# A change to a kernel

A Trainium2 kernel in raw Bass. Each change is traced through the code before it is run; then its result is given, and at the end why.

## The inputs

From the reference program:

~~~python
D_MODEL = 1024
BATCH = 1
SEQ = 512
DEPTH = 1
HEAD_DIM = 64
D_ATTN = D_MODEL // 2
D_RWKV = D_MODEL - D_ATTN
N_Q_HEADS = D_ATTN // HEAD_DIM
N_KV_HEADS = max(1, N_Q_HEADS // 4)
Q_PER_KV = N_Q_HEADS // N_KV_HEADS
D_KV = N_KV_HEADS * HEAD_DIM
WINDOW = 128
BLOCK = 128
N_BUCKETS = 32
MAX_DISTANCE = 128
N_RWKV_HEADS = D_RWKV // HEAD_DIM
LORA_DECAY = 64
LORA_ICLR = 64
LORA_GATE = 128
RWKV_COLS = 3 * D_RWKV + LORA_DECAY + LORA_ICLR + LORA_GATE
RWKV_SPLITS = (D_RWKV, 2 * D_RWKV, 3 * D_RWKV, 3 * D_RWKV + LORA_DECAY, 3 * D_RWKV + LORA_DECAY + LORA_ICLR)
D_IN = D_ATTN + 2 * D_KV + RWKV_COLS
D_FF = 4 * D_MODEL
CONV_WIDTH = 3
NORM_EPS = 1e-6
GN_EPS = 64e-5
NEG_INF = -1e30
DEPTH_2 = 2
ROT_DIM = HEAD_DIM // 4
ROPE_THETA = 500000.0
Q_BLOCK = 128
EPS = 1e-6
FOX_HEADS = D_MODEL // (2 * HEAD_DIM)
FOX_WIDTH = FOX_HEADS * HEAD_DIM
FOX_FGATE_BIAS = 3.0
DIFF_V_DIM = 2 * HEAD_DIM
DIFF_HEADS = D_MODEL // (2 * DIFF_V_DIM)
DSA_NOPE = HEAD_DIM - ROT_DIM
def setup_inputs(seed=0):
    out = dict(first_inputs(seed))
    for name, value in second_inputs(seed + 1).items():
        if name != "x":
            out[name + "_2"] = value
    return out
def setup_inputs(seed=0):
    import zlib
    import numpy as np
    out = dict(_drawn_inputs(seed))
    spreads = {}
    factors = {'norm_mix_post': 2.691,
     'norm_ffn_pre': 2.943,
     'norm_ffn_post': 3.988,
     'sinks': 4.297,
     'ln_x_g': 3.039,
     'attn_norm_2': 3.798,
     'ffn_norm_2': 4.288,
     'final_norm_2': 2.848,
     'ev_fgate_b_2': 5.496,
     'ev_lambda_q1_2': 3.653,
     'ev_lambda_k1_2': 2.684,
     'ev_subln_2': 7.25,
     'od_kv_norm_2': 8.0,
     'ffn_conv_b_2': 4.213}
    for name, (base, spread) in spreads.items():
        noise = np.random.default_rng([zlib.crc32(name.encode()), seed]).standard_normal(out[name].shape)
        drawn = base * np.exp(spread * noise) if base else spread * noise
        out[name] = __import__('jax').numpy.asarray(drawn.astype(out[name].dtype))
    for name, factor in factors.items():
        out[name] = (out[name] * factor).astype(out[name].dtype)
    return out
~~~

## The kernel

This version passes the check below. Parts that the changes do not touch are left out, as marked.

~~~python
from contextlib import ExitStack, contextmanager
import math
import numpy as np
import concourse.bass as bass
from concourse import mybir
ALU = mybir.AluOpType
ACT = mybir.ActivationFunctionType
AX = mybir.AxisListType
F32 = mybir.dt.float32
F32R = mybir.dt.float32r
P = 128
D = 1024
KD = D // P
S = 512
NT = S // P
HD = 64
NH = 8
# ... lines 18 to 24 left out
BUCKETS, WINDOW = 32, 128
RLEN = 384
EPS = 1e-6
# ... lines 28 to 30 left out
CST = {}
# ... lines 32 to 44 left out
def constants():
    c = np.zeros((P, CST_W), np.float32)
    def put(name, a):
        lo, hi = CST[name]
        c[:a.shape[0], lo:hi] = a
    i = np.arange(P)
    row, col = i[:, None], i[None, :]
# ... lines 52 to 73 left out
    hot = np.zeros((BUCKETS + 1, RLEN), np.float32)
# ... lines 75 to 86 left out
    def by(self, ins):
        ins.then_inc(self.h, 1)
        self.n += 1
        return ins
# ... lines 91 to 100 left out
def _program(nc, a, out, whole):
# ... lines 102 to 106 left out
    def sig(name, kept=False):
        names[0] += 1
        h = clear.pop() if clear and not kept else whole.enter_context(nc.semaphore(f"{name}_{names[0]}"))
        if not kept:
            here.append(h)
        return Signal(h)
# ... lines 113 to 126 left out
    banks = whole.enter_context(nc.psum_tensor("banks", [P, 8, 512], F32))
    bank = [banks[:, i, :] for i in range(8)]
    scratch = nc.dram_tensor("scratch", (NH, RLEN), F32, kind="Internal").ap()
    xT = sb(whole, "xT", [P, KD, S])
    cst = sb(whole, "cst", [P, 3 * P])
    ident, ones, pair = (cst[:, i * P:(i + 1) * P] for i in range(3))
    cosT, sinT = sb(whole, "cosT", [P, S]), sb(whole, "sinT", [P, S])
    NROW = 116
    pcol = sb(whole, "pcol", [P, NROW])
# ... lines 136 to 140 left out
        feed["hi"], feed["lo"] = (sb(feed["scope"], n, [P, KD, S], F32R, "right") for n in ("xhi", "xlo"))
        feed["acc"], feed["rs"] = (sb(feed["scope"], n, [P, S], F32, "right")[:, :] for n in ("acc", "rs"))
    def close_feed():
        feed["scope"].close()
    vec, rows_of = {}, []
# ... lines 146 to 162 left out
    RAW, CUT, AHEAD = 2, 4, 2
    LOADED = RAW + AHEAD
    raw = [sb(whole, f"raw{i}", [P, KD, P]) for i in range(RAW)]
    whi = [sb(whole, f"whi{i}", [P, KD, P], F32R) for i in range(CUT)]
    wlo = [sb(whole, f"wlo{i}", [P, KD, P], F32R) for i in range(CUT)]
    loaded = [sig(f"w_loaded{i}", True) for i in range(RAW)]
    w_hi, w_lo, w_used = (sig(n, True) for n in ("w_hi", "w_lo", "w_used"))
# ... lines 170 to 215 left out
    def load(sp, s):
        if s >= len(plan):
            return
        if s >= RAW:
            sp.wait_ge(w_lo.h, s - RAW + 1)
        for dst, src in plan[s](raw[s % RAW]):
            sp.dma_start(dst, src).then_inc(loaded[s % RAW].h, 16)
# ... lines 223 to 227 left out
    def split_hi(act, s):
        if s >= len(plan):
            return
        act.wait_ge(loaded[s % RAW].h, arrived[s])
        if s >= CUT:
            act.wait_ge(w_used.h, s - CUT + 1)
        n = height[s]
        w_hi.by(act.activation(whi[s % CUT][:, 0:n, :], raw[s % RAW][:, 0:n, :], ACT.Copy))
    def lower(pool, b, c, n):
        return pool.tensor_tensor(wlo[c][:, 0:n, :], raw[b][:, 0:n, :], whi[c][:, 0:n, :].bitcast(F32), ALU.subtract)
    def split_lo(pool, s):
        if s >= len(plan):
            return
        pool.wait_ge(w_hi.h, s + 1)
        w_lo.by(lower(pool, s % RAW, s % CUT, height[s]))
    def three_passes(pe, acc, b, n, hi, lo, first, last, ready=None):
# ... lines 244 to 251 left out
    def cst_dma(sp, dst, name, signal, rows_=P):
        lo, hi = CST[name]
        sp.dma_start(dst, a["cst"][0:rows_, lo:hi]).then_inc(signal.h, 16)
# ... lines 255 to 288 left out
    class Rstd:
# ... lines 290 to 294 left out
        def sums(self, pe, q, tile):
            for t in range(NT):
                x = t * self.n + q
                mm = pe.matmul(bank[self.base][:, x:x + 1], tile[:, t * P:(t + 1) * P], ones[:, 0:1], start=True, stop=True)
            return mm
        def pe(self, pe):
            pe.wait_ge(self.inverted.h, 1)
            for q in range(self.n):
                for t in range(NT):
                    x = t * self.n + q
                    mm = pe.matmul(bank[self.base - q][:, t * P:(t + 1) * P], self.st[:, 2, x:x + 1].broadcast_to([P, P]), ident,
                                   start=True, stop=True)
                mm.then_inc(self.spread.h, 1)
# ... lines 308 to 322 left out
        def pe(self, pe):
            pass
# ... lines 325 to 338 left out
    class Post:
# ... lines 340 to 345 left out
        def pe(self, pe):
            self.first.ready.by(self.first.sums(pe, 0, feed["acc"]))
            self.first.pe(pe)
# ... lines 349 to 363 left out
        def dve(self, dve):
            acc = feed["acc"]
# ... lines 366 to 402 left out
        def pe(self, pe, free, m):
            pass
# ... lines 405 to 419 left out
        def pe(self, pe, x):
            n, self.n = self.n, self.n + 1
            if n == 0:
                pe.wait_ge(self.got.h, 16)
            if n >= 3:
                pe.wait_ge(self.used.h, n - 2)
            pe.matmul(bank[4 + n % 3][:, :], self.sw[:, :], x, start=True, stop=True).then_inc(self.swapped.h, 1)
# ... lines 427 to 436 left out
    def in_turn(pe, s0, tiles_, hi, lo, ready):
        for k in range(KD):
            pe.wait_ge(ready.h, k + 1)
            for m in range(tiles_):
                b = (s0 + m) % CUT
                if k == 0:
                    pe.wait_ge(w_lo.h, s0 + m + 1)
                pe.matmul(bank[m][:, :], whi[b][:, k, :], hi[:, k, :], start=k == 0, stop=False)
                pe.matmul(bank[m][:, :], whi[b][:, k, :], lo[:, k, :], start=False, stop=False)
                mm = pe.matmul(bank[m][:, :], wlo[b][:, k, :], hi[:, k, :], start=False, stop=k == KD - 1)
                if k == KD - 1:
                    mm.then_inc(w_used.h, 1)
    def project(n, dst, lead=None, side=None, post=None, before=None, begun=0):
        s0 = state["s"]
        hi, lo, rs = feed["hi"], feed["lo"], feed["rs"]
# ... lines 452 to 530 left out
    class HeadNorm:
# ... lines 532 to 540 left out
        def pe(self, pe, s0):
            for k in range(KD):
                pe.wait_ge(self.ready.h, k + 1)
                for m in range(self.TILES):
                    b = (s0 + m) % CUT
                    if k == 0:
                        pe.wait_ge(w_lo.h, s0 + m + 1)
                    pe.matmul(bank[m][:, :], whi[b][:, k, :], self.hi[:, k, :], start=k == 0, stop=False)
                    pe.matmul(bank[m][:, :], whi[b][:, k, :], self.lo[:, k, :], start=False, stop=False)
                    mm = pe.matmul(bank[m][:, :], wlo[b][:, k, :], self.hi[:, k, :], start=False, stop=k == KD - 1)
                    if k == KD - 1:
                        mm.then_inc(w_used.h, 1)
                for h in {1: [0], 2: [1], 3: [2, 3]}.get(k, []):
                    self.mean(pe, h)
# ... lines 555 to 575 left out
        def dve(self, dve):
            dve.memset(self.const[:, 0:1], EPS).then_inc(self.set.h, 1)
            dve.memset(self.const[:, 1:2], math.log(self.gain)).then_inc(self.set.h, 1)
            for h in range(4):
                dve.tensor_tensor(self.sq[:, h, :], self.oT[:, 4 + h, :], self.oT[:, 4 + h, :], ALU.mult).then_inc(self.squared.h, 1)
# ... lines 581 to 588 left out
    def begin_next(pe, s, lowered):
        pe.wait_ge(w_lo.h, s + 1)
        three_passes(pe, bank[0][:, :], s % CUT, KD, lambda k: feed["hi"][:, k, :], lambda k: feed["lo"][:, k, :], True, True, lowered)\
            .then_inc(w_used.h, 1)
    def project_out(oT, scale, mixed=None, make_side=None, gain=None):
        s0, n = state["s"], KD
        nk = KD if mixed is None else KD // 2
        to = xT if mixed is None else mixed
        free, moved, uppered, lowered, squared, summed = (sig(x) for x in ("free", "moved", "uppered", "lowered", "squared", "summed"))
        with ExitStack() as ctx:
            hi, lo = sb(ctx, "hi", [P, nk, S], F32R), sb(ctx, "lo", [P, nk, S], F32R)
            sq, acc = sb(ctx, "sq", [P, 2, S]), feed["acc"]
# ... lines 601 to 612 left out
            def _(pe):
                if gain:
                    lead.pe(pe, s0)
                for m in range(lead.TILES if gain else 0, n):
                    s = s0 + m
                    pe.wait_ge(w_lo.h, s + 1)
                    if m >= 4:
                        pe.wait_ge(free.h, m - 3)
                    three_passes(pe, bank[m % 4][:, :], s % CUT, nk, lambda k: hi[:, k, :], lambda k: lo[:, k, :], True, True,
                                 lead.ready if m == 0 else None).then_inc(w_used.h, 1)
# ... lines 623 to 627 left out
            def _(act):
# ... lines 629 to 632 left out
                for m in range(n):
# ... lines 634 to 638 left out
                    if mixed is None:
                        act.activation(feed["hi"][:, m, :], xT[:, m, :], ACT.Identity, scale=col(scale[0], scale[1] + m)).then_inc(uppered.h, 1)
                    act.activation(sq[:, m % 2, :] if m else acc, to[:, m, :], ACT.Square).then_inc(squared.h, 1)
                    side.act(act, m)
            @block.vector
            def _(dve):
# ... lines 645 to 649 left out
                for m in range(n + 1):
                    side.dve_after(dve, chain, m)
                    if m < n:
                        dve.wait_ge(w_used.h, s0 + m + 1)
# ... lines 654 to 656 left out
                        dve.scalar_tensor_tensor(feed["lo"][:, m - 1, :], xT[:, m - 1, :], col(scale[0], scale[1] + m - 1),
                                                 feed["hi"][:, m - 1, :].bitcast(F32), ALU.mult, ALU.subtract).then_inc(lowered.h, 1)
                    if m >= 2:
                        dve.wait_ge(squared.h, m)
                        if m >= 3:
                            dve.wait_ge(summed.h, m - 2)
                        dve.tensor_tensor(acc, acc, sq[:, (m - 1) % 2, :], ALU.add).then_inc(summed.h, 1)
        state["s"] += n
    def ffn(w_up, ff, w_down, conv, first, pairs, parts, func, add, acc_to, make_lead=None, tail=None):
        hi, lo, rs, acc = feed["hi"], feed["lo"], feed["rs"], feed["acc"]
        with ExitStack() as ctx:
# ... lines 668 to 674 left out
            tapped, conved, gated, products, upper, split_ = (sig(n) for n in ("tapped", "conved", "gated", "products", "upper", "split"))
            scaled, uppered, squared, summed = (sig(n) for n in ("scaled", "uppered", "squared", "summed"))
            taken, lowered = sig("taken"), sig("lowered")
# ... lines 678 to 687 left out
            def hi_in_loop(act, s, i, n, turn_):
                act.wait_ge(loaded[s % RAW].h, i * (turn_ // RAW * 16) + arrived[s])
                act.wait_ge(w_used.h, i * turn_ + (s - CUT + 1))
                act.activation(whi[s % CUT][:, 0:n, :], raw[s % RAW][:, 0:n, :], ACT.Copy).then_inc(w_hi.h, 1)
            def lo_in_loop(pool, s, i, n, turn_):
                pool.wait_ge(w_hi.h, i * turn_ + (s + 1))
                lower(pool, s % RAW, s % CUT, n).then_inc(w_lo.h, 1)
# ... lines 695 to 709 left out
            def _(sp):
                def load_turns(s0, turns, turn_, src):
                    with sp.Fori(1, turns) as i:
                        for j in range(turn_):
                            sp.wait_ge(w_lo.h, i * turn_ + (s0 + j - RAW + 1))
# ... lines 715 to 723 left out
            def _(pe):
                def up(i, hold, j0=0, j1=4):
                    for j in range(j0, j1):
                        pe.wait_ge(w_lo.h, i * 4 + (up0 + j + 1))
                        if hold:
                            pe.wait_ge(conved.h, i * 4 + (j - 3))
                        three_passes(pe, bank[j][:, :], (up0 + j) % CUT, KD, lambda k: hi[:, k, :], lambda k: lo[:, k, :], True, True)\
                            .then_inc(w_used.h, 1)
# ... lines 732 to 747 left out
                def down(i, hold):
                    for j, (mt, k0, n) in enumerate(slots):
                        pe.wait_ge(w_lo.h, i * DN + (dn0 + j + 1))
                        if hold and k0 == 0:
                            pe.wait_ge(taken.h, (i - 1) * mts + (mt + 1))
                        if not hold:
                            pe.wait_ge(split_.h, k0 + n)
                        three_passes(pe, bank[4 + mt][:, :], (dn0 + j) % CUT, n, lambda k: ghi[:, k0 + k, :],
                                     lambda k: glo[:, k0 + k, :], k0 == 0, k0 + n == pairs).then_inc(w_used.h, 1)
# ... lines 757 to 762 left out
            def _(act):
                def turn(i, hold, last=False, split=True):
                    for j in range(4):
# ... lines 766 to 770 left out
                        if hold:
                            act.wait_ge(products.h, i * 2 + (j // 2 - 1))
# ... lines 773 to 796 left out
                def follow(m):
                    act.wait_ge(taken.h, m + 1)
                    if tail[0] == "feed":
                        act.activation(hi[:, m, :], xT[:, m, :], ACT.Identity, scale=col(tail[1], tail[2] + m)).then_inc(uppered.h, 1)
                    act.wait_ge(summed.h, m + 1)
                    act.activation(gate[0][:, :], acc_to[:, m, :], ACT.Square).then_inc(squared.h, 1)
# ... lines 803 to 812 left out
                if tail:
                    act.wait_ge(products.h, 2 * ups)
# ... lines 815 to 823 left out
            def _(dve):
# ... lines 825 to 828 left out
                def scale(i, j):
                    dve.wait_ge(w_used.h, i * 4 + (up0 + j + 1))
                    dve.tensor_tensor(bank[j % 4][:, :], bank[j % 4][:, :], rs, ALU.mult).then_inc(scaled.h, 1)
                def turn(i, base, last=False):
                    chain = Chain(dve, dve_chain, base)
                    for j in range(4):
# ... lines 835 to 842 left out
                        if j % 2 == 1:
# ... lines 844 to 846 left out
                            dve.tensor_tensor(gv[q][:, :], gate[q][:, :], cb[j][:, :], ALU.mult).then_inc(products.h, 1)
                            dve.wait_ge(products.h, i * 2 + (q + 1))
# ... lines 849 to 862 left out
                if tail:
                    dve.memset(acc, 0.0).then_inc(summed.h, 1)
                with dve.Fori(0, dns) as i:
                    for j, (mt, k0, n) in enumerate(slots):
                        if k0 + n == pairs:
                            dve.wait_ge(w_used.h, i * DN + (dn0 + j + 1))
                            m = i * mts + mt
                            if add:
                                dve.tensor_tensor(acc_to[:, m, :], bank[4 + mt][:, :], acc_to[:, m, :], ALU.add).then_inc(taken.h, 1)
                            else:
                                dve.tensor_copy(acc_to[:, m, :], bank[4 + mt][:, :]).then_inc(taken.h, 1)
# ... lines 874 to 877 left out
                            if tail:
                                dve.wait_ge(squared.h, m + 1)
                                dve.tensor_tensor(acc, acc, gate[0][:, :], ALU.add).then_inc(summed.h, 1)
# ... lines 881 to 885 left out
    def attend(units, lam=None):
        U = len(units)
        SETS, TURN, COPY, SUM = 2, 3, 4, 5
        scored, ready, barred, exped, inved, scanned, normed, halved, merged, flipped, ptaken, weighed, otaken = (
# ... lines 890 to 912 left out
        with ExitStack() as ctx:
# ... lines 914 to 938 left out
            def _(pe):
                for i in range(U + SUM):
                    if i < U:
                        x, w = units[i], units[i].w
                        if i >= SETS:
                            pe.wait_ge(ready.h, i - SETS + 1)
# ... lines 945 to 973 left out
            def _(dve):
                chain = Chain(dve, dve_chain)
                for i in range(U + SUM):
# ... lines 977 to 998 left out
                    if 0 <= u < U:
                        x, w = units[u], units[u].w
                        if x.sticking:
                            dve.wait_ge(ready.h, u + 1)
# ... lines 1003 to 1019 left out
            def _(act):
                if pairs:
                    act.preload_act_table_set("natural_log_exp_and_others")
                for i in range(U + COPY):
# ... lines 1024 to 1030 left out
                    if i < U:
# ... lines 1032 to 1043 left out
                        else:
                            act.wait_ge(ready.h, i + 1)
# ... lines 1046 to 1049 left out
    def rwkv(r, k, v, zg, aa, kk, decay, oT, attended, f):
        with ExitStack() as ctx:
# ... lines 1052 to 1054 left out
            with ExitStack() as c1:
                s_in, expd, pr, bsum = (sig(n) for n in ("s_in", "expd", "pr", "bsum"))
# ... lines 1057 to 1060 left out
                def _(sp):
                    cst_dma(sp, masks[:, :, :].rearrange("p l n -> p (l n)"), "packed", s_in)
# ... lines 1063 to 1093 left out
            with ExitStack() as c2:
# ... lines 1095 to 1100 left out
                made, took, copied, seeded, uppered, lowered = (
                    sig(n) for n in ("made", "took", "copied", "seeded", "uppered", "lowered"))
                read, u_done, kv_, z_done, produced, rtook, summed, otk, ftaken, decayed = (
                    sig(n) for n in ("read", "u_done", "kv", "z_done", "produced", "rtook", "summed", "otk", "ftaken", "decayed"))
                order = [(kind, t, 0) for kind in ("nt", "p0") for t in range(NT)]
                order += [("turn", x, 0) for x in range(8)]
                for l in range(1, LEVELS):
                    for kind in ("p", "tt", "t") if l < LEVELS - 1 else ("p", "tt"):
                        order += [(kind, t, l) for t in range(NT)]
                order += [(kind, t, 0) for kind in ("ak", "y", "w", "u") for t in range(NT)]
                where = {x: n for n, x in enumerate(order)}
                BY_ACT = ("turn", "t", "y", "w", "u")
# ... lines 1113 to 1119 stand in the diff
                    return slice(q * HALF + hh * C, q * HALF + hh * C + C)
                def of_head(q, hh):
                    return slice((2 * hh + q) * HD, (2 * hh + q + 1) * HD)
                def toks(t, c):
                    return slice(t * P + c * C, t * P + c * C + C)
                def mask(i):
                    return masks[:, i, :].rearrange("p (a b n) -> p a b n", a=1, b=1).broadcast_to([P, 2, 4, C])
# ... lines 1127 to 1130 left out
                def pool_part(pool):
# ... lines 1132 to 1141 left out
                    for c in range(NCH):
                        split_lo(pool, s0 + c + AHEAD)
                block = c2.enter_context(stage(pool_part))
                @block.sync
                def _(sp):
                    for c in range(NCH):
                        load(sp, s0 + LOADED + c)
                @block.tensor
                def _(pe):
                    for n, (kind, t, l) in enumerate(order):
# ... lines 1152 to 1168 left out
                        two = bank[2 * (n % 4)], bank[2 * (n % 4) + 1]
                        if kind == "turn":
# ... lines 1171 to 1173 left out
                            for j in range(2):
                                b = t % 2 * 2 + j
                                for m in range(4):
                                    mm = pe.transpose(two[j][:, m * P:(m + 1) * P], src[:, m, b * P:(b + 1) * P], ident)
                        elif kind in ("nt", "ak"):
                            src = aa if kind == "nt" else k
                            for q, c, hh in CROSSED:
# ... lines 1181 to 1212 left out
                    for ch in range(NCH):
# ... lines 1214 to 1233 left out
                        pe.wait_ge(w_lo.h, s0 + ch + 1)
# ... lines 1235 to 1245 left out
                        half_tile(ch, 1).then_inc(w_used.h, 1)
# ... lines 1247 to 1257 left out
                def _(dve):
                    chain = Chain(dve, dve_chain)
                    dve.memset(z[:, 0, :, :], 0.0).then_inc(z_done.h, 1)
                    for n, (kind, t, l) in enumerate(order):
# ... lines 1262 to 1264 left out
                        acc = both(n % 4)
# ... lines 1266 to 1277 left out
                    for ch in range(NCH):
# ... lines 1279 to 1286 left out
                        if ch < NCH - 1:
                            dve.wait_ge(kv_.h, ch + 1)
                            chain(dve.tensor_tensor(zn[:, :, :], bank[2][:, 0:HALF].rearrange("p (a b) -> p a b", a=4), z[:, ch % 4, :, :], ALU.add))
                            dve.tensor_tensor(z[:, (ch + 1) % 4, :, :], zn[:, :, :],
                                              pc[:, :, ch:ch + 1].broadcast_to([P, 4, HD]), ALU.mult).then_inc(z_done.h, 1)
                @block.scalar
                def _(act):
                    for kk_ in range(4):
                        act.activation(ahi[:, kk_, :], attended[:, kk_, :], ACT.Copy).then_inc(uppered.h, 1)
                    for n, (kind, t, l) in enumerate(order):
# ... lines 1297 to 1309 left out
                        ins.then_inc(copied.h, 1)
                    for ch in range(NCH):
                        t, c = ch // 2, ch % 2
                        split_hi(act, s0 + ch + AHEAD)
                        act.wait_ge(w_used.h, s0 + ch + 1)
# ... lines 1315 to 1319 left out
            with ExitStack() as c5:
                meaned, centred, squared, summed, rooted, gated, got, set_ = (
# ... lines 1322 to 1330 left out
                def _(pe):
                    for m in range(4):
                        pe.matmul(bank[m][:, :], pair, oT[:, m, :], start=True, stop=True).then_inc(meaned.h, 1)
                    for m in range(4):
                        pe.wait_ge(squared.h, m + 1)
# ... lines 1336 to 1340 left out
                def _(act):
                    chain = Chain(act, act_chain)
                    act.preload_act_table_set("natural_log_exp_and_others")
                    for m in range(4):
                        act.wait_ge(centred.h, m + 1)
                        act.activation(sqd[:, m, :], dd[:, m, :], ACT.Square).then_inc(squared.h, 1)
# ... lines 1347 to 1364 left out
    class TableSide(Side):
        CONV, ANGLES = 1, 3
        def __init__(self, ctx):
            self.c1row, self.c2row = sb(ctx, "c1row", [2 * FF1 // P, 4, P]), sb(ctx, "c2row", [2 * FF2 // P, 2, 4, P])
            self.tables = Tables(ctx, cosT, sinT)
            self.s_c, self.packed = sig("s_c"), sig("packed")
# ... lines 1371 to 1376 left out
        def pe(self, pe, free, m):
            n1, n2 = 2 * FF1 // P, 2 * FF2 // P
            if m == self.CONV:
                pe.wait_ge(self.s_c.h, 6 * 16)
                for t in range(4):
                    pe.transpose(bank[6][:, t * n1:(t + 1) * n1], self.c1row[:, t, :], ident[0:n1, 0:n1])
                for l in range(2):
                    for t in range(4):
                        mm = pe.transpose(bank[7][:, (l * 4 + t) * n2:(l * 4 + t + 1) * n2], self.c2row[:, l, t, :], ident[0:n2, 0:n2])
                mm.then_inc(self.packed.h, 1)
# ... lines 1387 to 1389 left out
        def dve_after(self, dve, chain, m):
            n1, n2 = 2 * FF1 // P, 2 * FF2 // P
            if m == self.CONV + 1:
                dve.wait_ge(self.packed.h, 1)
# ... lines 1394 to 1400 left out
    def first_stage(oT, r, k, v, zt, zg, aa, unit_k, decay):
        s0, n, LEAD = state["s"], len(ORDER1), 2
        UNITS, PAIRS, TURNS = 4 * NT, 4, 3
        hi, lo, rs, acc = feed["hi"], feed["lo"], feed["rs"], feed["acc"]
        with ExitStack() as ctx:
            xin = oT.rearrange("p k s -> p (k s)").rearrange("p (t d) -> p t d", t=NT)
            shifted = r[:, :, :].rearrange("p a b -> p (a b)").rearrange("p (h x) -> p h x", h=NH)
            prow, sq = sb(ctx, "prow", [P, P]), sb(ctx, "sq", [P, 2, S])
            table, hot, row = sb(ctx, "table", [BUCKETS + 1, NH]), sb(ctx, "hot", [BUCKETS + 1, RLEN]), sb(ctx, "row", [NH, RLEN])
            flip, bias = sb(ctx, "flip", [P, P]), sb(ctx, "bias", [P, NH, 2 * P])
            sinks, nsinks, keepmix = sb(ctx, "sinks", [P, NH]), sb(ctx, "nsinks", [P, NH]), sb(ctx, "keepmix", [P, 14])
# ... lines 1412 to 1414 left out
            pt = [sb(ctx, f"pt{i}", [P, 2, 2 * P]) for i in range(2)]
            mx = [sb(ctx, f"mx{i}", [P, 3, 2]) for i in range(2)]
            rstd = Rstd(ctx, 1, D, EPS, 3)
            lora, inside, rated = cosT, sinT, vT
            halved, mixin, roots = sb(ctx, "halved", [P, 8]), sb(ctx, "mixin", [P, S]), sb(ctx, "roots", [P, S])
            roots = [roots, mixin]
# ... lines 1421 to 1426 stand in the diff
                sig(x) for x in ("rowed", "copied", "packed", "turned", "taken", "uppered", "ready", "squared", "summed"))
            known, flipped_b, biased, scaled, tapped, moved = (
                sig(x) for x in ("known", "flipped_b", "biased", "scaled", "tapped", "moved"))
            vturned, vtaken, scored, masked, exped, normed, flipped, ptaken, weighed, otaken = (
                sig(x) for x in ("vturned", "vtaken", "scored", "masked", "exped", "normed", "flipped", "ptaken", "weighed", "otaken"))
# ... lines 1432 to 1466 left out
            def pool_part(pool):
                for first, cnt, ap in rows_of[8:]:
                    pool.dma_start(prow[first:first + cnt, :], ap).then_inc(s_p.h, 16)
                def add(kk):
                    pool.wait_ge(squared.h, kk + 1)
# ... lines 1472 to 1484 stand in the diff
            def _(sp):
                x = a["x"][0].rearrange("(t p) d -> p t d", p=P)
# ... lines 1487 to 1501 stand in the diff
                        sp.dma_start(lora[HD:P, :], a["w_iclr_up"][0]).then_inc(s_l.h, 16)
# ... lines 1503 to 1514 stand in the diff
                    if kk >= 4:
                        pe.wait_ge(taken.h, kk - 4 + 2)
# ... lines 1517 to 1533 stand in the diff
                    if m >= TURNS:
# ... lines 1535 to 1542 stand in the diff
                            pe.wait_ge(s_l.h, 48)
                            pe.wait_ge(tanhed.h, 1)
                        else:
                            pe.wait_ge(ratesof.h, m - RANK)
                        pe.matmul(bank[3][:, :], lora[h * HD:(h + 1) * HD, i * P:(i + 1) * P], zt[h * HD:(h + 1) * HD, :],
                                  start=True, stop=True).then_inc(ranked.h, 1)
                    i = key_of(m, KSUM)
                    if i is not None:
# ... lines 1551 to 1555 left out
                        pe.matmul(bank[3][:, :], pair, sq[:, i % 2, :], start=True, stop=True).then_inc(ksummed.h, 1)
# ... lines 1557 to 1567 left out
                    if m == FIRST + 1:
                        pe.wait_ge(moved.h, at_v + 1)
                        pe.wait_ge(masked.h, 2)
                        for t in range(NT):
                            mm = pe.transpose(bank[7][:, t * P:(t + 1) * P], vT[:, t * P:(t + 1) * P], ident)
                        mm.then_inc(vturned.h, 1)
                    for u in turning(m):
# ... lines 1575 to 1579 left out
                        for g in range(2):
                            for j in range(w // P):
                                c0 = 2 * P - w + j * P
                                mm = pe.transpose(bank[6][:, (2 * g + j) * P:(2 * g + j + 1) * P], ex[u % 2][:, g, c0:c0 + P], ident)
                        mm.then_inc(flipped.h, 1)
                    for u in summing(m):
# ... lines 1586 to 1590 left out
                            pe.wait_ge(otaken.h, u)
                        c0 = u % 4 * P
                        for j in range(w // P):
                            for g in range(2):
                                mm = pe.matmul(bank[7][g * HD:(g + 1) * HD, c0:c0 + P], vt[:, lo_ // P + j, g * HD:(g + 1) * HD],
                                               pt[u % 2][:, g, j * P:(j + 1) * P], start=j == 0, stop=j == w // P - 1, skip_group_check=True)
# ... lines 1597 to 1619 stand in the diff
                chain = Chain(act, act_chain)
                act.preload_act_table_set("exp_and_others")
                act.wait_ge(known.h, 1)
                def root(i):
                    act.wait_ge(bounded.h, i + 1)
                    chain(act.activation(roots[i % 2][:, :], roots[i % 2][:, :], ACT.Ln))
                    act.activation(roots[i % 2][:, :], roots[i % 2][:, :], ACT.Exp, scale=-0.5).then_inc(rooted.h, 1)
                for m in range(n):
                    if m >= 2:
                        split_hi(act, s0 + m + AHEAD)
# ... lines 1630 to 1670 left out
                    if i is not None:
# ... lines 1672 to 1676 left out
                        act.activation(sq[:, i % 2, :], unit_k[:, i, :], ACT.Square).then_inc(ksquared.h, 1)
                    if m == UNITS + 1:
                        act.preload_act_table_set("natural_log_exp_and_others")
                    i = key_of(m, KSUM + 1)
                    if i is not None:
                        root(i)
                root(3)
# ... lines 1684 to 1693 stand in the diff
                        dve.tensor_copy(xT[:, kk, :], bank[4 + kk % 4][:, :]).then_inc(taken.h, 1)
                    if kk >= 1:
                        dve.wait_ge(taken.h, kk + 1)
# ... lines 1697 to 1702 stand in the diff
                chain(dve.tensor_scalar(halved[:, :], pcol[:, vec["w0"]:vec["w0"] + 8], 0.5, None, ALU.mult))
                rstd.dve(dve)
                dve.wait_ge(rstd.spread.h, 1)
                dve.tensor_copy(rs, rstd.of()).then_inc(known.h, 1)
                dve.wait_ge(known.h, 1)
# ... lines 1708 to 1711 left out
                for m in range(n):
                    x = bank[m % TURNS]
                    dve.wait_ge(w_used.h, s0 + m + 1)
# ... lines 1715 to 1763 left out
    class EvenSide(Side):
# ... lines 1765 to 1776 left out
        def sp(self, sp):
            sp.dma_start(self.fb[:, :], a["ev_fgate_b_2"].rearrange("o h -> h o")).then_inc(self.got.h, 16)
            for i, n in enumerate(("q1", "q2", "k1", "k2")):
                sp.dma_start(self.ls[:, i, :], a[f"ev_lambda_{n}_2"][0:1, :].broadcast_to([P, HD])).then_inc(self.got.h, 16)
# ... lines 1781 to 1791 left out
        def pe(self, pe, free, m):
            def turn_(dst_bank, srcs):
                for q, src in enumerate(srcs):
                    mm = pe.transpose(dst_bank[:, q * P:(q + 1) * P], src, ident)
                mm.then_inc(self.filled.h, 1)
            if self.PICKS <= m < self.TURNS_A:
                pe.wait_ge(self.made.h, 2)
                for h in (2 * (m - self.PICKS), 2 * (m - self.PICKS) + 1):
                    if h >= 4:
                        pe.wait_ge(self.emptied.h, h - 3)
                    pe.matmul(bank[4 + h % 4][:, :], self.pick[:, h, :], self.w, start=True, stop=True).then_inc(self.filled.h, 1)
            if self.TURNS_A <= m < self.TURNS_A + NT:
                t = m - self.TURNS_A
                pe.wait_ge(free.h, 5)
                pe.wait_ge(self.emptied.h, NH + t - 3)
                turn_(bank[4 + t], [self.av[:, q, t * P:(t + 1) * P] for q in range(4)])
            if self.TURNS_B <= m < self.TURNS_B + NT:
                t = m - self.TURNS_B
                pe.wait_ge(free.h, 17)
                pe.wait_ge(self.emptied.h, NH + NT + t)
                turn_(bank[7], [self.bv[:, q, t * P:(t + 1) * P] for q in range(4)])
            if m in self.rotated:
                pe.wait_ge(free.h, m + 1)
                self.rot.pe(pe, self.rotated[m])
        def dve(self, dve, chain, free):
# ... lines 1817 to 1822 left out
            dve.tensor_scalar(self.af[0:NH, :], self.af[0:NH, :], self.fb[:, 0:1], None, ALU.add).then_inc(self.made.h, 1)
# ... lines 1824 to 1877 left out
        def pe(self, pe, free, m):
            if m in self.tiles:
                pe.wait_ge(free.h, m + 1)
                self.rot.pe(pe, self.tiles[m])
# ... lines 1882 to 1884 left out
    class Indexer(Side):
# ... lines 1886 to 1895 left out
            self.sq = sb(ctx, "sq", [P, S])
# ... lines 1897 to 1922 left out
        def pe(self, pe, free, m):
            if m == 1:
                pe.wait_ge(self.clipped.h, len(self.order))
            if m in self.rotated:
                pe.wait_ge(free.h, m + 1)
                self.rot.pe(pe, self.rotated[m])
            if m == self.ckv_at + 2:
                pe.wait_ge(self.squared.h, 1)
                pe.matmul(bank[7][:, :], ones, self.sq[:, :], start=True, stop=True).then_inc(self.summed.h, 1)
        def act(self, act, m):
            if m == self.ckv_at + 2:
                act.wait_ge(self.scaled.h, self.ckv_at + 1)
                act.activation(self.sq[:, :], self.ckv, ACT.Square).then_inc(self.squared.h, 1)
            if m == 14:
                act.wait_ge(self.meaned.h, 1)
                act.activation(self.sq[:, :], self.part[:, 0, :], ACT.Sqrt).then_inc(self.rooted.h, 1)
# ... lines 1939 to 1992 left out
            sq_, sk_, sv_ = (sb(ctx, n, [P, 4, S]) for n in ("sq", "sk", "sv"))
# ... lines 1994 to 2059 left out
    def final():
        with ExitStack() as ctx:
            res = sb(ctx, "res", [P, 2, NT, 4 * P])
            turned, stored = sig("turned"), sig("stored")
            copied = [sig("copied_act"), sig("copied_dve")]
# ... lines 2065 to 2077 left out
            def _(act):
                rs_.act(act)
                act.wait_ge(rs_.inverted.h, 1)
                for n in range(0, 2 * NT, 2):
                    act.wait_ge(turned.h, n + 1)
                    act.activation(res[:, n // NT, n % NT, :], bank[n][:, :], ACT.Identity, scale=rs_.st[:, 2, n % NT:n % NT + 1]).then_inc(copied[0].h, 1)
            @block.vector
            def _(dve):
                rs_.dve(dve)
                dve.wait_ge(rs_.inverted.h, 1)
                for n in range(1, 2 * NT, 2):
                    dve.wait_ge(turned.h, n + 1)
                    dve.tensor_scalar(res[:, n // NT, n % NT, :], bank[n][:, :], rs_.st[:, 2, n % NT:n % NT + 1], None, ALU.mult)\
                       .then_inc(copied[1].h, 1)
            @block.sync
            def _(sp):
                for n in range(2 * NT):
                    q, t = n // NT, n % NT
                    sp.wait_ge(copied[n % 2].h, n // 2 + 1)
# ... lines 2097 to 2151 left out
~~~

## The check

Each version is built for the chip and then run in the instruction-level simulator with its race detector on. The run must end, and the outputs must be finite and agree with the reference within bounds. A version can fail by a data race, a semaphore race, a deadlock, NaN or inf, wrong values, a read of memory that it has not written, or a refusal by the build. The simulator fills memory that was never written with NaN and refuses most reads of bytes that still belong to an earlier tile. The race detector takes semaphore waits and drains, with what follows from them, as order. Queue order serves between TensorE's matmuls and transposes, except in the row-tile case below; on another engine it does not order a compute instruction's write after an earlier compute instruction's read, whatever the distance. It also counts as data races, when nothing orders them, two engines on one PSUM bank and 32-partition quadrant, reads included; two matmuls from different row tiles of one tiling mode into one bank and quadrant; and two Pool instructions in which different Q7 cores both read or both write the same 16 partitions, the cores being counted from each operand's start partition. A wait on an engine's compute instruction covers its earlier compute instructions. Most reads of SBUF or PSUM bytes last written under another tensor's name are refused, padding included.

## Change 1, to the kernel above

~~~diff
--- before.py
+++ after.py
@@ -1113,7 +1113,7 @@
                 nth = [sum((x[0] in BY_ACT) == (kind in BY_ACT) for x in order[:n]) for n, (kind, *_) in enumerate(order)]
                 def wait_taken(eng, n):
                     eng.wait_ge((copied if order[n][0] in BY_ACT else took).h, nth[n] + 1)
-                CROSSED = [(x, y, hh) for two in (((0, 0), (1, 1)), ((0, 1), (1, 0))) for hh in range(4) for x, y in two]
+                CROSSED = [(x, y, hh) for hh in range(4) for x, y in ((0, 0), (1, 1), (0, 1), (1, 0))]
                 def part(b):
                     return slice(b * C, b * C + C)
                 def at(q, hh):
@@ -1421,6 +1421,7 @@
             s_l, tanhed, ranked, ratesof, scanned, keyed, ksquared, ksummed, bounded, rooted = (
                 sig(x) for x in ("s_l", "tanhed", "ranked", "rates", "scanned", "keyed", "ksquared", "ksummed", "bounded", "rooted"))
             s_p = sig("s_p", True)
+            s_gain, gained, columned = sig("s_gain"), sig("gained"), sig("columned")
             s_x = [sig("s_x0"), sig("s_x1")]
             s_cst, s_q, s_t, s_f, s_row = (sig(x) for x in ("s_cst", "s_q", "s_t", "s_f", "s_row"))
             rowed, copied, packed, turned, taken, uppered, ready, squared, summed = (
@@ -1472,13 +1473,13 @@
                     if kk >= 2:
                         pool.wait_ge(summed.h, kk - 1)
                     pool.tensor_tensor(acc, acc, sq[:, kk % 2, :], ALU.add).then_inc(summed.h, 1)
+                for m in range(LEAD):
+                    split_lo(pool, s0 + m)
                 for kk in range(1, KD):
                     add(kk)
-                    if kk == 3:
-                        split_lo(pool, s0)
-                    if kk == 5:
-                        split_lo(pool, s0 + 1)
-                for m in range(2, n + AHEAD):
+                    if kk == 4:
+                        split_lo(pool, s0 + LEAD)
+                for m in range(LEAD + 1, n + AHEAD):
                     split_lo(pool, s0 + m)
             block = ctx.enter_context(stage(pool_part))
             @block.sync
@@ -1487,15 +1488,15 @@
                 sp.dma_start(cst[:, :], a["cst"][:, 0:3 * P]).then_inc(s_cst.h, 16)
                 for q in range(2):
                     sp.dma_start(xin[:, :, q * 4 * P:(q + 1) * 4 * P], x[:, :, q * 4 * P:(q + 1) * 4 * P]).then_inc(s_x[q].h, 16)
-                for s in range(RAW):
-                    load(sp, s0 + s)
+                    load(sp, s0 + q)
+                cst_dma(sp, flip[:, :], "flip", s_f)
+                sp.dma_start(sinks[:, :], a["sinks"][0:1, :].broadcast_to([P, NH])).then_inc(s_f.h, 16)
                 sp.wait_ge(copied.h, 1)
                 sp.dma_start(scratch[:, :], row[:, :]).then_inc(s_row.h, 16)
-                cst_dma(sp, flip[:, :], "flip", s_f)
-                sp.dma_start(sinks[:, :], a["sinks"][0:1, :].broadcast_to([P, NH])).then_inc(s_f.h, 16)
+                load(sp, s0 + RAW)
                 sp.wait_ge(s_row.h, 16)
                 sp.dma_start(shifted, bass.AP(tensor=scratch.tensor, offset=0, ap=[[1, P], [RLEN, NH], [1, 2 * P]])).then_inc(s_row.h, 16)
-                for m in range(RAW, n + LOADED):
+                for m in range(RAW + 1, n + LOADED):
                     load(sp, s0 + m)
                     if m == RAW + 2:
                         sp.dma_start(lora[0:HD, :], a["w_decay_up"][0]).then_inc(s_l.h, 16)
@@ -1503,12 +1504,9 @@
                         cst_dma(sp, inside[:, :], "inside", s_l)
             @block.tensor
             def _(pe):
-                pe.wait_ge(s_t.h, 48)
-                pe.matmul(bank[3][0:NH, 0:RLEN], table[:, :], hot[:, :], start=True, stop=True).then_inc(rowed.h, 1)
                 pe.wait_ge(s_cst.h, 16)
-                pe.wait_ge(s_q.h, 16 * 8)
-                pe.wait_ge(s_p.h, 16 * (len(rows_of) - 8))
-                pe.transpose(bank[2][:, 0:NROW], prow[0:NROW, :], ident[0:NROW, 0:NROW]).then_inc(packed.h, 1)
+                pe.wait_ge(s_gain.h, 16)
+                pe.transpose(bank[2][:, 0:KD], prow[0:KD, :], ident[0:KD, 0:KD]).then_inc(gained.h, 1)
                 for kk in range(KD):
                     if kk % 4 == 0:
                         pe.wait_ge(s_x[kk // 4].h, 16)
@@ -1517,17 +1515,45 @@
                     for t in range(NT):
                         mm = pe.transpose(bank[4 + kk % 4][:, t * P:(t + 1) * P], xin[:, t, kk * P:(kk + 1) * P], ident)
                     mm.then_inc(turned.h, 1)
-                in_turn(pe, s0, LEAD, hi, lo, ready)
-                pe.wait_ge(copied.h, 1)
-                pe.wait_ge(summed.h, KD - 1)
-                rstd.ready.by(rstd.sums(pe, 0, acc))
+                pe.wait_ge(s_t.h, 48)
+                pe.matmul(bank[3][0:NH, 0:RLEN], table[:, :], hot[:, :], start=True, stop=True).then_inc(rowed.h, 1)
+                pe.wait_ge(s_q.h, 16 * 7)
+                pe.wait_ge(s_p.h, 16 * (len(rows_of) - 8))
+                pe.transpose(bank[2][:, 0:NROW], prow[0:NROW, :], ident[0:NROW, 0:NROW]).then_inc(packed.h, 1)
+                def products(m, k):
+                    b = (s0 + m) % CUT
+                    pe.matmul(bank[m][:, :], whi[b][:, k, :], hi[:, k, :], start=k == 0, stop=False)
+                    pe.matmul(bank[m][:, :], whi[b][:, k, :], lo[:, k, :], start=False, stop=False)
+                    return pe.matmul(bank[m][:, :], wlo[b][:, k, :], hi[:, k, :], start=False, stop=k == KD - 1)
+                for m in range(LEAD):
+                    pe.wait_ge(w_lo.h, s0 + m + 1)
+                    for k in range(KD // 2):
+                        if m == 0:
+                            pe.wait_ge(ready.h, k + 1)
+                        products(m, k)
+                for k in range(KD // 2, KD):
+                    pe.wait_ge(ready.h, k + 1)
+                    for m in range(LEAD):
+                        mm = products(m, k)
+                        if k == KD - 1:
+                            mm.then_inc(w_used.h, 1)
+                pe.wait_ge(w_lo.h, s0 + LEAD + 1)
+                pe.wait_ge(columned.h, 1)
+                for k in range(KD):
+                    mm = products(LEAD, k)
+                    if k == KD // 2:
+                        pe.wait_ge(copied.h, 1)
+                        pe.wait_ge(summed.h, KD - 1)
+                        rstd.ready.by(rstd.sums(pe, 0, acc))
+                mm.then_inc(w_used.h, 1)
+                rstd.pe(pe)
                 pe.wait_ge(taken.h, KD + 1)
                 pe.wait_ge(s_row.h, 32)
                 pe.wait_ge(s_f.h, 32)
                 for q in range(4):
                     pe.matmul(bank[4 + q][:, :], flip[:, :], shifted[:, 2 * q:2 * q + 2, :].rearrange("p h x -> p (h x)"),
                               start=True, stop=True).then_inc(flipped_b.h, 1)
-                for m in range(LEAD, n):
+                for m in range(LEAD + 1, n):
                     pe.wait_ge(w_lo.h, s0 + m + 1)
                     if m == 3:
                         pe.wait_ge(known.h, 1)
@@ -1535,8 +1561,6 @@
                         pe.wait_ge(moved.h, m - TURNS + 1)
                     three_passes(pe, bank[m % TURNS][:, :], (s0 + m) % CUT, KD, lambda kk: hi[:, kk, :], lambda kk: lo[:, kk, :], True, True)\
                         .then_inc(w_used.h, 1)
-                    if m == 2:
-                        rstd.pe(pe)
                     i, h = low_rank(m)
                     if i is not None:
                         if m == RANK:
@@ -1597,23 +1621,29 @@
                         mm.then_inc(weighed.h, 1)
             @block.scalar
             def _(act):
+                act.dma_start(prow[0:KD, :], rows_of[0][2]).then_inc(s_gain.h, 16)
                 act.dma_start(table[0:BUCKETS, :], a["rel_bias"]).then_inc(s_t.h, 16)
                 lo_ = CST["ones"][0]
                 act.dma_start(table[BUCKETS:BUCKETS + 1, :], a["cst"][0:1, lo_:lo_ + NH]).then_inc(s_t.h, 16)
                 cst_dma(act, hot[:, :], "onehot", s_t, BUCKETS + 1)
-                for first, cnt, ap in rows_of[:8]:
+                for first, cnt, ap in rows_of[1:8]:
                     act.dma_start(prow[first:first + cnt, :], ap).then_inc(s_q.h, 16)
+                def square(kk):
+                    if kk >= 3:
+                        act.wait_ge(summed.h, kk - 2)
+                    act.activation(sq[:, kk % 2, :] if kk else acc, xT[:, kk, :], ACT.Square).then_inc(squared.h, 1)
                 for kk in range(KD):
                     act.wait_ge(taken.h, kk + 2)
                     act.activation(hi[:, kk, :], xT[:, kk, :], ACT.Identity, scale=col("norm_mix_pre", kk)).then_inc(uppered.h, 1)
-                    if kk >= 3:
-                        act.wait_ge(summed.h, kk - 2)
-                    act.activation(sq[:, kk % 2, :] if kk else acc, xT[:, kk, :], ACT.Square).then_inc(squared.h, 1)
-                    if kk in (2, 4):
-                        split_hi(act, s0 + kk // 2 - 1)
-                split_hi(act, s0 + 2)
+                    if kk in (0, 3, 6):
+                        split_hi(act, s0 + kk // 3)
+                    if kk >= 2:
+                        square(kk - 2)
+                square(KD - 2)
+                square(KD - 1)
+                act.preload_act_table_set("sqrt_and_others")
+                split_hi(act, s0 + 3)
                 rstd.act(act)
-                split_hi(act, s0 + 3)
                 for q in range(4):
                     act.wait_ge(flipped_b.h, q + 1)
                     biased.by(act.activation(bias[:, 2 * q:2 * q + 2, :].rearrange("p h x -> p (h x)"), bank[4 + q][:, :], ACT.Copy))
@@ -1684,10 +1714,8 @@
             @block.vector
             def _(dve):
                 chain = Chain(dve, dve_chain)
-                dve.wait_ge(rowed.h, 1)
-                dve.tensor_scalar(row[:, :], bank[3][0:NH, 0:RLEN], HD ** 0.5, None, ALU.mult).then_inc(copied.h, 1)
-                dve.wait_ge(packed.h, 1)
-                dve.tensor_copy(pcol[:, :], bank[2][:, 0:NROW]).then_inc(taken.h, 1)
+                dve.wait_ge(gained.h, 1)
+                dve.tensor_copy(pcol[:, 0:KD], bank[2][:, 0:KD]).then_inc(taken.h, 1)
                 for kk in range(KD + 1):
                     if kk < KD:
                         dve.wait_ge(turned.h, kk + 1)
@@ -1697,6 +1725,12 @@
                         dve.wait_ge(uppered.h, kk)
                         dve.scalar_tensor_tensor(lo[:, kk - 1, :], xT[:, kk - 1, :], col("norm_mix_pre", kk - 1), hi[:, kk - 1, :].bitcast(F32),
                                                  ALU.mult, ALU.subtract).then_inc(ready.h, 1)
+                    if kk == 5:
+                        dve.wait_ge(rowed.h, 1)
+                        dve.tensor_scalar(row[:, :], bank[3][0:NH, 0:RLEN], HD ** 0.5, None, ALU.mult).then_inc(copied.h, 1)
+                dve.wait_ge(packed.h, 1)
+                dve.tensor_copy(pcol[:, KD:NROW], bank[2][:, KD:NROW]).then_inc(columned.h, 1)
+                dve.wait_ge(columned.h, 1)
                 dve.tensor_scalar(keepmix[:, :], pcol[:, vec["mix"]:vec["mix"] + 14], -1.0, 1.0, ALU.mult, ALU.add)
                 dve.wait_ge(s_f.h, 32)
                 chain(dve.tensor_scalar(nsinks[:, :], sinks[:, :], -1.0, None, ALU.mult))
~~~

### Trace

1. The hunks, in order.
- `CROSSED` in `rwkv`: the order of the `(q, c, hh)` triples changes, and with it the order of the "nt" and "ak" matmuls into `two`.
- New signals `s_gain`, `gained`, `columned`.
- Pool: `split_lo` of s0 and s0+1 moves ahead of the adds, s0+2 follows `add(4)`, the rest start at 3.
- SP: loads interleave with the `xin` DMAs, `flip` and `sinks` move earlier, `load(s0+2)` moves between the `scratch` write and its read.
- PE: an early transpose of `prow[0:8]` into `bank[2][:, 0:8]`. The `table` matmul (bank 3) and the full transpose into `bank[2][:, 0:116]` move behind the `xin` transposes. `in_turn` becomes `products` on banks 0, 1, 2. `rstd.sums` and `rstd.pe` move.
- The removed `if m == 2: rstd.pe(pe)`.
- ACT: the first `rows_of` DMA goes to `s_gain`, `s_q` carries 7 DMAs, squares lag by two, `split_hi` is repositioned, a table preload is added.
- DVE: the `pcol` copy splits into columns 0:8 (`taken`) and 8:116 (`columned`); the `row` scaling moves to kk == 5.

2. `CROSSED`. Old order, first eight: (0,0,0), (1,1,0), (0,0,1), (1,1,1) … (1,1,3); then (0,1,0), (1,0,0) … (1,0,3). New order: (0,0,0), (1,1,0), (0,1,0), (1,0,0), then the same for hh = 1 to 3. The set of 16 triples is unchanged. In both orders q and c each change between most neighbours. The matmul in `for q, c, hh in CROSSED` is left out, so which of q and c picks the row tile, bank and quadrant is not printed. The question whether two row tiles now meet in one bank and quadrant stays open. The check's rule takes no queue distance as order across row tiles, and no printed line adds or removes a semaphore inside this loop, so a permutation keeps the same pairs.

3. Bank 2, first use. PE waits `s_cst` ≥ 16 and `s_gain` ≥ 16, one DMA each, then `pe.transpose(bank[2][:, 0:KD], prow[0:KD, :], ident[0:KD, 0:KD])`: input [8,128], output [128,8] fp32, same form as the 116-row one. DVE waits `gained` ≥ 1 and copies to `pcol[:, 0:8]`, `taken` = 1. The xT copy of kk gives `taken` = kk+2, as before, ending at 9 = KD+1. That `rows_of[0]` is `norm_mix_pre` with 8 rows from 0 is set in lines left out; `col("norm_mix_pre", kk)` needs exactly those columns.

4. Bank 2, second write. Is the DVE read of step 3 ordered before the 116-column transpose? At kk = 4 PE runs `pe.wait_ge(taken.h, kk - 4 + 2)`, that is `taken` ≥ 2, which covers the copy that gave 1. The full transpose comes after that loop. It waits `s_q` ≥ 112 for 7 DMAs of `rows_of[1:8]` and `s_p` in full; rows 0:8 are covered by `s_gain`.

5. Bank 2, third write. `products(2, k)` starts with `start=True` after `pe.wait_ge(columned.h, 1)`. DVE's `tensor_copy(pcol[:, KD:NROW], …)` waits `packed` ≥ 1 and increments `columned`. Write, read, write are chained. DVE also waits `columned` itself before `keepmix` reads `pcol`. Between `packed` and `columned` PE writes only banks 0 and 1. Other readers of `pcol[:, 8:]` on ACT come after `act.wait_ge(known.h, 1)`, which follows the copy on DVE.

6. Bank 3. The `table` matmul writes it after `s_t` ≥ 48; DVE reads at kk == 5 after `rowed`, giving `copied` = 1. `rstd.sums` writes `bank[3][:, 0:4]` at k = 4 of tile 2, after `copied` ≥ 1 and `summed` ≥ 7. The Trainium skill, PSUM — Partial Sum Buffer, states that a first matmul clears written-bits only in its own bank, so the open group in bank 2 keeps accumulating. `rstd.pe` writes bank 3 after `inverted` ≥ 1; its position, just after tile 2's increment of `w_used`, equals the old `m == 2` place.

7. Can DVE's wait on `rowed` cycle? PE needs `taken` ≥ 5 for kk = 7, reached at DVE kk = 3. PE then issues the `table` matmul with only a DMA wait. DVE at kk = 5 proceeds. DVE's later `packed` wait depends on DMAs alone.

8. ACT, DVE and Pool by hand.
- ACT kk = 0: `hi[0]`, `split_hi(s0)` needs load s0, which SP issues with no `w_lo` wait if s0 is the first slot. Pool: `split_lo(s0)`, then waits `w_hi` for s0+1, given at ACT kk = 3, which needs `taken` ≥ 5 and load s0+1.
- ACT: `square(0)` at kk = 2, `square(1)` at 3, `square(2)` at 4, none waiting on Pool. `square(3)` at kk = 5 needs `summed` ≥ 1: `add(1)` needs `squared` ≥ 2, available.
- ACT kk = 6: `split_hi(s0+2)` needs load s0+2. SP issues it after `copied` ≥ 1 and `w_lo` ≥ s0+1. `copied` comes at DVE kk = 5, which needs `uppered` ≥ 5, given at ACT kk = 4. No cycle.
- `square(4)` follows that split. Pool `add(4)` needs `squared` ≥ 5, then `split_lo(s0+2)` finds `w_hi` = s0+3.
- `square(5)`, `(6)`, `(7)` need `summed` ≥ 3, 4, 5, from adds 3, 4, 5; add 5 needs `squared` ≥ 6 and follows the split. `add(7)` gives `summed` = 7.

9. Reuse of `sq`. `square(3)` overwrites slot 1, read by `add(1)`, after `summed` ≥ 1; `square(7)` overwrites slot 1 after `summed` ≥ 5, the increment of `add(5)`. `square(kk-2)` reads xT already covered by `taken` ≥ kk+2. On Pool, `add(1)` reads `acc` from `square(0)`, covered by `squared` ≥ 2; `split_lo` touches other buffers.

10. Weights. `split_hi(s0+3)` needs load s0+3, first in SP's final loop, after `s_row` ≥ 16 and `w_lo` ≥ s0+2, both independent of `rstd.act`. `raw[0]` is reloaded only after `w_lo` ≥ s0+1, itself after `w_hi`. `load(s0+4)` needs `split_lo(s0+2)`, done. The two `s_row` DMAs stay separated by the wait at 16. `w_used` counts s0+1, s0+2 at k = 7 for m = 0, 1, then s0+3. Each bank sees start at k = 0 and stop at k = 7, with `ready` ≥ k+1 before use.

11. The `shifted` DMA writes `r`, not `xin`'s `oT`, and keeps its waits. `flip` and `sinks` are read after `s_f` ≥ 32. The bias matmuls keep `taken` ≥ 9 for banks 4 to 7. The wait `moved` applies from m ≥ TURNS = 3, so tile 2 loses none.

12. Weighing. No printed line gives a race, a cycle or a wrong count. The riskiest new access is tile 2's first matmul over `bank[2]` while it holds the `pcol` columns, closed by `pe.wait_ge(columned.h, 1)`. The reorder of `CROSSED` feeds unprinted matmuls and is the remaining doubt, as a possible bank conflict across row tiles. The forecast is a pass.

Verdict before the run: it passes the check (chance of passing: 66 in 100).

### Result

The version passed the check. It also gave the right result on a Trainium2 chip.

## Why change 1 passed

A near version failed with a data race:

~~~text
PsumBankConflict: PSUM bank conflict (core 0): DVE READ(banks) and the earlier PE WRITE(banks) both use PSUM bank 3, partitions 0-31, and nothing orders them: the earlier instruction is PE instruction #35 and engine DVE is only synchronized with PE instructions through #34.
Prior Instruction I-165 :  PE Matmult wait:S[s_p_79]>=144 out=[dt.float32@banks_set+1920:[[4096, 128], [1, 116]]] in=[dt.float32@cst_2_set:[[384, 116], [1, 116]], dt.float32@prow_38_set:[[128, 116], [1, 128]]] start_tensor_calc=True stop_tensor_calc=True is_transpose=True tile_size=(128, 128) tile_position=(0, 0)  update:S[packed_92]++1
[cut]
~~~

From that version to this one:

~~~diff
--- before.py
+++ after.py
@@ -1520,5 +1520,5 @@
                 pe.wait_ge(s_q.h, 16 * 7)
                 pe.wait_ge(s_p.h, 16 * (len(rows_of) - 8))
-                pe.transpose(bank[3][:, RLEN:RLEN + NROW], prow[0:NROW, :], ident[0:NROW, 0:NROW]).then_inc(packed.h, 1)
+                pe.transpose(bank[2][:, 0:NROW], prow[0:NROW, :], ident[0:NROW, 0:NROW]).then_inc(packed.h, 1)
                 def products(m, k):
                     b = (s0 + m) % CUT
@@ -1539,9 +1539,9 @@
                             mm.then_inc(w_used.h, 1)
                 pe.wait_ge(w_lo.h, s0 + LEAD + 1)
+                pe.wait_ge(columned.h, 1)
                 for k in range(KD):
                     mm = products(LEAD, k)
                     if k == KD // 2:
                         pe.wait_ge(copied.h, 1)
-                        pe.wait_ge(columned.h, 1)
                         pe.wait_ge(summed.h, KD - 1)
                         rstd.ready.by(rstd.sums(pe, 0, acc))
@@ -1730,5 +1730,5 @@
                         dve.tensor_scalar(row[:, :], bank[3][0:NH, 0:RLEN], HD ** 0.5, None, ALU.mult).then_inc(copied.h, 1)
                 dve.wait_ge(packed.h, 1)
-                dve.tensor_copy(pcol[:, KD:NROW], bank[3][:, RLEN + KD:RLEN + NROW]).then_inc(columned.h, 1)
+                dve.tensor_copy(pcol[:, KD:NROW], bank[2][:, KD:NROW]).then_inc(columned.h, 1)
                 dve.wait_ge(columned.h, 1)
                 dve.tensor_scalar(keepmix[:, :], pcol[:, vec["mix"]:vec["mix"] + 14], -1.0, 1.0, ALU.mult, ALU.add)
~~~

The tightest place is the moved `pe.transpose(... prow[0:NROW, :] ...)`, which now follows the `table` matmul with only DMA waits (`s_q`, `s_p`) between them. DVE reads `bank[3][0:NH, 0:RLEN]` at kk == 5 after `dve.wait_ge(rowed.h, 1)` alone.

The near version sent the transpose to `bank[3][:, RLEN:RLEN + NROW]`. The message names it: I-165, 116 columns at offset 1920 = 3 × 512 + 384, updating `packed`. DVE is synchronized through PE #34 and the transpose is #35. One 8-row transpose and 32 `xin` transposes make the `table` matmul #34, which increments `rowed`. The `pcol` copy waits `packed` and so covers #35, which leaves as the reader the `row` scaling, whose partitions 0:8 lie in quadrant 0-31. Columns 0:384 and 384:500 are disjoint, but the check's rule counts two engines on one bank and quadrant as a race. The Trainium skill, PSUM — Partial Sum Buffer, states the same from trn2 measurements: disjoint columns still collide. The near version on a chip: not run.

This version writes `bank[2][:, 0:NROW]` instead. The earlier DVE read of `bank[2][:, 0:KD]` is covered by `pe.wait_ge(taken.h, kk - 4 + 2)`, 2 at kk = 4, and the later read waits `packed`. Bank 2 is also tile 2's accumulator, so `pe.wait_ge(columned.h, 1)` moved ahead of `products(LEAD, k)`; no run shows that wait missing. Bank 3's next write, `rstd.sums`, waits `copied` ≥ 1.

The trace in hindsight. Steps 4 to 6 decided it: each write to banks 2 and 3 traced there was chained to the read before it by `taken`, `columned`, `copied` and `inverted`. Step 5's remark that PE writes only banks 0 and 1 between `packed` and `columned` touches the risk, but no step noted that the transpose's choice of bank 2 keeps it off DVE's bank 3 read. Step 2 rested on the left-out `CROSSED` matmul, step 3 on the left-out `rows_of[0]`, step 6 on `Rstd`'s left-out constructor, step 8 on s0 being the first slot. The pass settles the `CROSSED` doubt for the race detector and the `rows_of[0]` layout for the values.

To carry over. When a PE write to PSUM is moved next to another one, list by bank and 32-partition quadrant which other engine's reads can be in flight, since disjoint columns give no protection. If the chosen bank is also an accumulator, check that the wait on its reader stands before the group's first matmul.
